# Identity matrix built on the Vector engine, per-segment DRAM views, and straight-line emission of the engine queues

A Trainium2 kernel in Tile, reviewed for correctness before it was run.

## The reference

~~~python
import numpy as np
def setup_inputs():
    batch, m, k, n = 16, 512, 1024, 768
    return {
        "x": np.random.randn(batch, m, k).astype(np.float32),
        "weight": np.random.randn(k, n).astype(np.float32),
        "sub_value": np.random.randn(batch, m, n).astype(np.float32),
    }
def reference(x: np.ndarray, weight: np.ndarray, sub_value: np.ndarray) -> np.ndarray:
    return (np.matmul(x, weight) - sub_value).astype(np.float32)
import numpy as _np_drawn
_drawn = setup_inputs
def setup_inputs():
    _np_drawn.random.seed(147538502)
    return _drawn()
~~~

## The kernel before

This version passed the check below.

~~~python
from contextlib import ExitStack
import concourse.bass as bass
import concourse.tile as tile
from concourse import bass_utils, mybir
from concourse._compat import with_exitstack
from concourse.ordered_engine_set import OrderedEngineSet
P = 128
Q = 32
F32 = mybir.dt.float32
F16 = mybir.dt.float16
S = 8
NX, NSO = 16, 32
N16, NXT, NPT, NPO = 4, 4, 2, 3
N16P, NXTP = 2, 1
TA = 2
CA = 2
LEAD_DVE = 7
LEAD_TURN = 5
EARLY = 4
PER = 6
HEAD = 3
ON_DVE = frozenset(range(10, 60, 6))
NEAR = 140
HEAD_SLOT = None
LOOP = (4, 6, 10)
TRANSFERS = [
    ('x', 0, 1), ('w', 0, 1), ('x', 1, 1), ('w', 1, 1), ('x', 2, 1), ('w', 2, 1),
    ('x', 3, 2), ('w', 3, 1), ('s', 0, 1), ('x', 5, 3), ('s', 1, 3), ('x', 8, 4),
    ('s', 4, 4), ('x', 12, 4), ('s', 8, 8), ('x', 16, 2), ('x', 18, 6), ('s', 16, 8),
    ('x', 24, 8), ('o', 0, 8), ('s', 24, 8), ('x', 32, 8), ('s', 32, 8), ('x', 40, 8),
    ('o', 8, 8), ('o', 16, 8), ('s', 40, 8), ('x', 48, 8), ('s', 48, 8), ('x', 56, 8),
    ('o', 24, 8), ('o', 32, 8), ('s', 56, 8), ('o', 40, 8), ('o', 48, 8), ('o', 56, 5),
    ('o', 61, 2), ('o', 63, 1),
]
class Queue:
    def __init__(self, nc, engine):
        self.nc, self.engine, self.ops, self.seen = nc, engine, [], {}
    def add(self, make, waits=(), then=None, always=False):
        need = []
        for sem, value in waits:
            if value > 0 and (always or self.seen.get(sem.name, 0) < value):
                self.seen[sem.name] = value
                need.append((sem, value))
        self.ops.append((make, need, then))
    def emit(self, ops, value=lambda sem, v: v, after=lambda sem: None):
        for make, need, then in ops:
            for sem, v in need[:-1]:
                self.engine.wait_ge(sem, value(sem, v))
                after(sem)
            ins = make()
            if need:
                sem, v = need[-1]
                ins.wait_op(sem, value(sem, v), "sem-ge")
                after(sem)
            if then:
                ins.then_inc(*then)
    def emit_loop(self, bodies):
        first, second = bodies[0], bodies[1]
        sems, firsts, steps = {}, {}, {}
        for one in bodies:
            assert [[s.name for s, _ in n] for _, n, _ in one] == [[s.name for s, _ in n] for _, n, _ in first]
        for make, need, then in first:
            for sem, v in need:
                sems[sem.name] = sem
                firsts.setdefault(sem.name, []).append(v)
        later = {}
        for make, need, then in second:
            for sem, v in need:
                later.setdefault(sem.name, []).append(v)
        grow = {s: later[s][0] - firsts[s][0] for s in firsts}
        for n, one in enumerate(bodies):
            at = {s: iter(v) for s, v in firsts.items()}
            for _, need, _ in one:
                for sem, v in need:
                    assert v == next(at[sem.name]) + n * grow[sem.name]
        for s, v in firsts.items():
            steps[s] = [b - a for a, b in zip(v, v[1:] + [v[0] + grow[s]])]
        regs = {s: self.engine.alloc_register(f"at_{s}") for s in sems}
        for s, r in regs.items():
            self.engine.reg_mov(r, firsts[s][0])
        left = {s: iter(v) for s, v in steps.items()}
        def after(sem):
            step = next(left[sem.name])
            if step:
                self.engine.reg_add(regs[sem.name], regs[sem.name], step)
        with self.nc.Fori(0, len(bodies), engines=OrderedEngineSet([self.engine.engine]), head_slot=HEAD_SLOT):
            self.emit(first, value=lambda sem, v: regs[sem.name], after=after)
@with_exitstack
def kernel_body(
    ctx: ExitStack,
    tc: tile.TileContext,
    x: bass.AP,
    weight: bass.AP,
    sub_value: bass.AP,
    out: bass.AP,
):
    nc = tc.nc
    x_flat = x.flatten_outer_dims()
    sub_flat = sub_value.flatten_outer_dims()
    out_flat = out.flatten_outer_dims()
    M_TOT, K = x_flat.shape
    _, N = weight.shape
    n_mt = M_TOT // P
    NS = N // 2
    KW = K // 2
    n_c = KW // P
    x_s = x_flat.rearrange("(s p j) k -> s p j k", p=P, j=S)
    sub_s = sub_flat.rearrange("(s p j) n -> s p j n", p=P, j=S)
    out_s = out_flat.rearrange("(s p j) n -> s p j n", p=P, j=S)
    w_c = weight.rearrange("(c p r) n -> c p r n", p=P, r=2)
    section = ctx.enter_context(ExitStack())
    section.enter_context(tc.tile_critical(no_gpsimd_drain=True))
    def sbuf(name, shape, dtype):
        return ctx.enter_context(nc.sbuf_tensor(name, shape, dtype)).ap()
    def psum(name, shape, dtype):
        return ctx.enter_context(nc.psum_tensor(name, shape, dtype)).ap()
    ident = sbuf("ident", [P, P], F32)
    w_sb = sbuf("w_sb", [P, n_c, 2, N], F16)
    x_ring = sbuf("x_ring", [P, NX, K], F32)
    so_ring = sbuf("so_ring", [P, NSO, N], F32)
    x16_b = sbuf("x16_b", [P, N16, K], F16)
    xt_b = sbuf("xt_b", [P, NXT, K], F16)
    x16p_b = sbuf("x16p_b", [P, N16P, 2, K], F16)
    xtp_b = sbuf("xtp_b", [P, NXTP, 2, K], F16)
    idle_w = sbuf("idle_w", [P, P], F16)
    stub = sbuf("stub", [P, 2], F16)
    mark = sbuf("mark", [P, 1], F32)
    idle_x = sbuf("idle_x", [P, 512], F16)
    pt_b = psum("pt_b", [P, NPT, K], F16)
    po_b = psum("po_b", [P, NPO, 2, 512], F32)
    counter = {}
    for name in ("ident", "idle", "w", "cast", "evac", "pair", "turn", "mul", "finish"):
        counter[name] = tc.alloc_semaphore(name)
    so_far = dict.fromkeys(counter, 0)
    def count(name):
        so_far[name] += 1
        return (counter[name], 1)
    sp, pe = Queue(nc, nc.sync), Queue(nc, nc.tensor)
    act, dve, pool = Queue(nc, nc.scalar), Queue(nc, nc.vector), Queue(nc, nc.gpsimd)
    pool.add(lambda: nc.gpsimd.memset(idle_w, 0.0), then=count("idle"))
    pool.add(lambda: nc.gpsimd.memset(idle_x, 0.0), then=count("idle"))
    pool.add(lambda: nc.gpsimd.memset(ident, 0.0), then=count("ident"))
    pool.add(lambda: nc.gpsimd.affine_select(
        out=ident, in_=ident, compare_op=mybir.AluOpType.not_equal, fill=1.0, base=0,
        pattern=[[-1, P]], channel_multiplier=1,
    ), waits=[(counter["ident"], 1)], then=count("ident"))
    ready = (counter["pair"], counter["evac"])
    def loaded_matmul(out, weights, moving, start, stop):
        with nc.discard():
            full = nc.tensor.matmul(out, weights, moving, start=start, stop=stop).ins
        return nc.tensor.add_instruction(mybir.InstMatmult(
            name=nc.get_next_instruction_name(), engine=full.engine, ins=list(full.ins), outs=list(full.outs),
            start_tensor_calc=full.start_tensor_calc, stop_tensor_calc=full.stop_tensor_calc,
            tile_size=full.tile_size, tile_position=full.tile_position, ldweights=False,
        ))
    landed = {}
    cast_at, evac_at, pair_at, turn_at, mul_at, finish_at, w_at = {}, {}, {}, {}, {}, {}, {}
    slot = {}
    used = dict.fromkeys(("x16", "xt", "x16p", "xtp", "pt", "po"), 0)
    holder = {}
    def take(pool_name, n, mi):
        b = used[pool_name] % n
        used[pool_name] += 1
        slot[pool_name, mi] = b
        before = holder.get((pool_name, b))
        holder[pool_name, b] = mi
        return b, before
    todo = list(TRANSFERS)
    done = {"w": set(), "x": set(), "s": set(), "o": set(), "cast": set(), "finish": set()}
    staged = {}
    lanes = []
    of_x, of_s, of_o = {}, {}, {}
    known = set()
    def lane(tag):
        for one in lanes:
            if one["tags"] <= known:
                break
        else:
            one = {"sem": tc.alloc_semaphore(f"lane{len(lanes)}"), "value": 0, "tags": set()}
            lanes.append(one)
        one["value"] += 16
        one["tags"].add(tag)
        return one["sem"], one["value"]
    def issue():
        nonlocal known
        while todo:
            kind, at, n = todo[0]
            span = set(range(at, at + n))
            old = {t - NX if kind == "x" else t - NSO for t in span}
            need, by = {
                "w": (set(), "o"),
                "x": ({t for t in old if t >= 0}, "cast"),
                "s": ({t for t in old if t >= 0}, "o"),
                "o": (span, "finish"),
            }[kind]
            if not need <= done[by]:
                return
            todo.pop(0)
            done[kind] |= span
            if kind == "w":
                first = NSO - 2 * (n_c - at)
                st = so_ring[:, first : first + 2]
                sem, value = lane((kind, at))
                sp.add(lambda st=st, at=at: nc.sync.dma_start(out=st, in_=w_c[at]), then=(sem, 16))
                for r in range(2):
                    dve.add(
                        lambda at=at, r=r, st=st: nc.vector.tensor_copy(out=w_sb[:, at, r], in_=st[:, r]),
                        waits=[(sem, value)], then=count("w"),
                    )
                    staged[first + r] = so_far["w"]
                w_at[at] = so_far["w"]
                continue
            ring, size, view = {
                "x": (x_ring, NX, x_s), "s": (so_ring, NSO, sub_s), "o": (so_ring, NSO, out_s)
            }[kind]
            here = ring[:, at % size : at % size + n]
            there = view[at // S][:, at % S : at % S + n]
            waits = []
            if kind == "x" and need:
                waits.append((counter["cast"], max(cast_at[t] for t in need)))
                last = max(need, key=lambda t: cast_at[t])
                known |= {tag for t, tag in of_x.items() if t in cast_at and cast_at[t] <= cast_at[last]}
            if kind == "s":
                for t in need:
                    waits.append(landed["o", t])
                    known.add(of_o[t])
                for t in span:
                    if t % NSO in staged:
                        waits.append((counter["w"], staged.pop(t % NSO)))
                        known |= {("w", c) for c in w_at if w_at[c] <= waits[-1][1]}
            if kind == "o":
                waits.append((counter["finish"], max(finish_at[t] for t in need)))
                known |= {of_s[t] for t in finish_at if finish_at[t] <= max(finish_at[u] for u in need)}
            sem, value = lane((kind, at))
            for t in span:
                landed[kind, t] = (sem, value)
                {"x": of_x, "s": of_s, "o": of_o}[kind][t] = (kind, at)
            if kind == "o":
                here, there = there, here
            sp.add(lambda here=here, there=there: nc.sync.dma_start(out=here, in_=there), waits, (sem, 16))
    def cast(mi):
        assert mi in done["x"]
        done["cast"].add(mi)
        x_in = x_ring[:, mi % NX]
        first = mi - mi % 2
        waits = [landed["x", mi]]
        if first in ON_DVE:
            if mi == first:
                b, before = take("x16p", N16P, mi)
                if before is not None:
                    waits.append((counter["pair"], pair_at[before]))
            to = x16p_b[:, slot["x16p", first], mi - first]
        else:
            b, before = take("x16", N16, mi)
            if before is not None:
                waits.append((counter["turn"], turn_at[before]))
            to = x16_b[:, b]
        act.add(lambda: nc.scalar.copy(out=to, in_=x_in), waits, count("cast"))
        cast_at[mi] = so_far["cast"]
        issue()
    def transposes(mi):
        def one(c):
            def f():
                waits = []
                if c == 0:
                    b, before = take("pt", NPT, mi)
                    waits.append((counter["cast"], cast_at[mi]))
                    if before is not None:
                        waits.append((counter["evac"], evac_at[before]))
                b = slot["pt", mi]
                words = pt_b[:, b].bitcast(F32)[:, c * P : (c + 1) * P]
                from_ = x16_b[:, slot["x16", mi]].bitcast(F32)[:, c * P : (c + 1) * P]
                last = c == n_c - 1
                pe.add(lambda: nc.tensor.transpose(words, from_, ident), waits, count("turn") if last else None)
                if last:
                    turn_at[mi] = so_far["turn"]
                    waits = [(counter["turn"], turn_at[mi])]
                    if mi - mi % 2 == EARLY:
                        if mi == EARLY:
                            take("xtp", NXTP, mi)
                        to = xtp_b[:, slot["xtp", EARLY], mi - EARLY]
                    else:
                        d, before = take("xt", NXT, mi)
                        if before is not None:
                            waits.append((counter["mul"], mul_at[before]))
                        to = xt_b[:, d]
                    act.add(lambda: nc.scalar.copy(out=to, in_=pt_b[:, b]), waits, count("evac"))
                    evac_at[mi] = so_far["evac"]
            return f
        return [one(c) for c in range(n_c)]
    def transposes_dve(mi):
        x16 = x16p_b[:, slot["x16p", mi]].bitcast(F32).rearrange("p j (c q) -> p (j c) q", c=n_c)
        blocks = [(a, b) for a in range(P // Q) for b in range(P // Q)]
        def one(n, a, b):
            def f():
                waits = []
                if n == 0:
                    d, before = take("xtp", NXTP, mi)
                    waits.append((counter["cast"], cast_at[mi + 1]))
                    if before is not None:
                        waits.append((counter["mul"], mul_at[before + 1]))
                xt = xtp_b[:, slot["xtp", mi]].bitcast(F32).rearrange("p j (c m) -> p (j c) m", c=n_c)
                last = n == len(blocks) - 1
                dve.add(lambda: nc.vector.transpose(
                    xt[b * Q : (b + 1) * Q, :, a * Q : (a + 1) * Q],
                    x16[a * Q : (a + 1) * Q, :, b * Q : (b + 1) * Q],
                ), waits, count("pair") if last else None)
                if last:
                    pair_at[mi] = so_far["pair"]
            return f
        return [one(n, a, b) for n, (a, b) in enumerate(blocks)]
    def matmuls(mi, c):
        first = mi - mi % 2
        on_dve = first in ON_DVE or first == EARLY
        waits = []
        if c == 0:
            b, before = take("po", NPO, mi)
            if on_dve:
                waits.append((counter["pair"], pair_at[first]))
            if not on_dve:
                waits.append((counter["evac"], evac_at[mi]))
            elif mi == first:
                waits.append((counter["evac"], evac_at[mi + 1 if mi == EARLY else mi - 1]))
            if before is not None:
                waits.append((counter["finish"], finish_at[before]))
        if mi < HEAD:
            waits.append((counter["w"], w_at[c]))
        xt = xtp_b[:, slot["xtp", first], mi - first] if on_dve else xt_b[:, slot["xt", mi]]
        po = po_b[:, slot["po", mi]]
        for r in range(2):
            weights = xt[:, 2 * P * c + r : 2 * P * (c + 1) : 2]
            pe.add(lambda weights=weights: nc.tensor.ldweights(weights, tile_position=(0, 0)), [w for w in waits if w[0] in ready])
            waits = [w for w in waits if w[0] not in ready]
            for h in range(2):
                last = c == n_c - 1 and r == 1 and h == 1
                pe.add(lambda r=r, h=h, weights=weights: loaded_matmul(
                    po[:, h, :NS],
                    weights,
                    w_sb[:, c, r, h * NS : (h + 1) * NS],
                    start=(c == 0 and r == 0),
                    stop=(c == n_c - 1 and r == 1),
                ), waits, count("mul") if last else None)
                waits = []
        if c == n_c - 1:
            mul_at[mi] = so_far["mul"]
    def finish(mi):
        assert mi in done["s"]
        done["finish"].add(mi)
        o = so_ring[:, mi % NSO].rearrange("p (h n) -> p h n", h=2)
        po = po_b[:, slot["po", mi]]
        dve.add(lambda: nc.vector.tensor_tensor(
            out=o, in0=po[:, :, :NS], in1=o, op=mybir.AluOpType.subtract
        ), [landed["s", mi], (counter["mul"], mul_at[mi])], count("finish"))
        finish_at[mi] = so_far["finish"]
        issue()
    issue()
    def idle(n):
        pe.add(lambda: nc.tensor.ldweights(idle_w, tile_position=(0, 0)), [(counter["idle"], 2)])
        for _ in range(n):
            pe.add(lambda: loaded_matmul(po_b[:, NPO - 1, 0], idle_w, idle_x, start=True, stop=True))
    def lead(mi):
        return LEAD_DVE if mi - mi % 2 in ON_DVE else TA + CA
    def transpose_tile(mi):
        for f in transposes(mi):
            f()
    idle(13)
    cast(0)
    pe.add(lambda: loaded_matmul(po_b[:, NPO - 1, 0], idle_w, idle_x, start=True, stop=True), [(counter["ident"], 2)])
    transpose_tile(0)
    idle(5)
    matmuls(0, 0)
    cast(1)
    transpose_tile(1)
    idle(4)
    matmuls(0, 1)
    matmuls(1, 0)
    matmuls(1, 1)
    cast(2)
    transpose_tile(2)
    idle(3)
    matmuls(0, 2)
    matmuls(1, 2)
    for c in range(3):
        matmuls(2, c)
    cast(3)
    transpose_tile(3)
    for mi in range(HEAD):
        matmuls(mi, 3)
        finish(mi)
    cast(HEAD + 1)
    transpose_tile(HEAD + 1)
    ahead = HEAD + TA
    if EARLY is not None:
        cast(HEAD + 2)
        tr = transposes(HEAD + 2)
        for c in range(n_c):
            matmuls(HEAD, c)
            for f in tr[2 * c : 2 * c + 2] if c < 2 else []:
                f()
        finish(HEAD)
        ahead += 1
    if EARLY is not None:
        pool.add(lambda: nc.gpsimd.memset(mark, 0.0), [(counter["evac"], evac_at[EARLY + 1])], count("pair"))
        pair_at[EARLY] = so_far["pair"]
    for mi in range(ahead, n_mt):
        if mi - lead(mi) <= HEAD:
            cast(mi)
    waiting = []
    marks = {}
    for mi in range(HEAD + (EARLY is not None), n_mt):
        marks[mi] = len(pe.ops)
        if LOOP and mi >= LOOP[0] and (mi - LOOP[0]) % LOOP[1] == 0 and mi <= LOOP[0] + LOOP[1] * LOOP[2]:
            pe.seen.clear()
        t = mi + TA
        tr = transposes(t) if ahead <= t < n_mt and t - t % 2 not in ON_DVE else []
        for c in range(n_c):
            matmuls(mi, c)
            if tr:
                tr[c]()
        for t in range(max(mi, ahead), n_mt + 2 * (EARLY is not None)):
            if t - (lead(t) if t < n_mt else LEAD_DVE) == mi:
                cast(t) if t < n_mt else act.add(
                    lambda t=t: nc.scalar.copy(out=stub[:, t - n_mt : t - n_mt + 1], in_=ident[:, :1]), [(counter["ident"], 2)], count("cast")
                )
        finish(mi)
        if mi + LEAD_TURN in ON_DVE:
            waiting += transposes_dve(mi + LEAD_TURN)
        for f in waiting[:PER]:
            f()
        del waiting[:PER]
    assert not todo
    marks[n_mt] = len(pe.ops)
    engines = OrderedEngineSet([mybir.EngineType.PE, mybir.EngineType.DVE, mybir.EngineType.Activation])
    for q in (sp, pool):
        q.emit(q.ops)
    turn = nc.alloc_registers("turn", engines=engines)
    nc.regs_mov(turn, 0)
    nc.br("turn_head", engines=engines)
    with nc.body("turn_head", valid_engines=engines):
        nc.br_cmp(turn, 0, on_true="past", on_false="work", comp_op="IS_EQ", engines=engines)
    with nc.body("work", valid_engines=engines):
        act.emit(act.ops)
        dve.emit(dve.ops[:NEAR])
        first, size, times = LOOP
        pe.emit(pe.ops[: marks[first]])
        ends = [marks[first + size * n] for n in range(times + 1)]
        pe.emit_loop([pe.ops[a:b] for a, b in zip(ends, ends[1:])])
        pe.emit(pe.ops[ends[-1] :])
        nc.br("past", engines=engines)
    with nc.body("past", valid_engines=engines):
        nc.regs_alu(turn, turn, 1, op=mybir.AluOpType.add)
        nc.br_cmp(turn, 2, on_true="turn_head", on_false="rest", comp_op="IS_LT", engines=engines)
    nc.switch_bb("rest")
    dve.emit(dve.ops[NEAR:])
    left = [one for one in lanes if not one["tags"] <= known]
    last = next(one for one in left if of_o[n_mt - 1] in one["tags"])
    for one in left:
        if one is not last:
            nc.sync.wait_ge(one["sem"], one["value"])
    section.close()
    with tc.tile_critical(sync_engine=mybir.EngineType.SP, no_gpsimd_drain=True):
        nc.sync.wait_ge(last["sem"], last["value"])
_INS = ['x', 'weight', 'sub_value']
_OUTS = [((16, 512, 768), 'float32')]
def kernel(**inputs):
    import numpy as _np
    import concourse.bacc as _bacc
    import concourse.tile as _tile
    from concourse import mybir as _mybir
    from concourse.bass_utils import run_bass_kernel_spmd as _run
    nc = _bacc.Bacc("TRN2", target_bir_lowering=False, num_devices=1)
    arrays, args = {}, []
    for name in _INS:
        a = _np.ascontiguousarray(inputs[name])
        if a.dtype.kind in "iu":
            a = a.astype(_np.int64)
        arrays[f"in_{name}_dram"] = a
        args.append(nc.dram_tensor(f"in_{name}_dram", a.shape, _mybir.dt.from_np(a.dtype), kind="ExternalInput").ap())
    for i, (shape, dtype) in enumerate(_OUTS):
        dt = _mybir.dt.from_np(_np.dtype(dtype))
        args.append(nc.dram_tensor(f"out_{i}_dram", shape, dt, kind="ExternalOutput").ap())
    with _tile.TileContext(nc) as tc:
        kernel_body(tc, *args)
    r = _run(nc, [arrays], core_ids=[0])
    got = tuple(r.results[0][f"out_{i}_dram"] for i in range(len(_OUTS)))
    return got[0]
~~~

## The change

The kernel computes `x @ weight - sub_value` with hand-placed semaphores on five queues. This version builds the transpose identity on the Vector engine: a running count along each row is compared with its 32×32 transpose, so GPSIMD no longer needs `affine_select`. DRAM views now come from a `SEGMENTS` table through `view(flat, at, n)`. The two-turn branch structure around the compute queues is dropped: SP, Pool, ACT and DVE are emitted straight, and only PE keeps its `Fori` loop.

~~~diff
--- before.py
+++ after.py
@@ -7,9 +7,9 @@
 P = 128
 Q = 32
 F32 = mybir.dt.float32
 F16 = mybir.dt.float16
-S = 8
+SEGMENTS = [(at, 8) for at in range(0, 64, 8)]
 NX, NSO = 16, 32
 N16, NXT, NPT, NPO = 4, 4, 2, 3
 N16P, NXTP = 2, 1
 TA = 2
@@ -19,9 +19,8 @@
 EARLY = 4
 PER = 6
 HEAD = 3
 ON_DVE = frozenset(range(10, 60, 6))
-NEAR = 140
 HEAD_SLOT = None
 LOOP = (4, 6, 10)
 TRANSFERS = [
     ('x', 0, 1), ('w', 0, 1), ('x', 1, 1), ('w', 1, 1), ('x', 2, 1), ('w', 2, 1),
@@ -103,19 +102,24 @@
     n_mt = M_TOT // P
     NS = N // 2
     KW = K // 2
     n_c = KW // P
-    x_s = x_flat.rearrange("(s p j) k -> s p j k", p=P, j=S)
-    sub_s = sub_flat.rearrange("(s p j) n -> s p j n", p=P, j=S)
-    out_s = out_flat.rearrange("(s p j) n -> s p j n", p=P, j=S)
+    def view(flat, at, n):
+        first, size = next(one for one in SEGMENTS if one[0] <= at < sum(one))
+        assert at + n <= first + size
+        rows = flat[first * P : (first + size) * P].rearrange("(p j) c -> p j c", p=P, j=size)
+        return rows[:, at - first : at - first + n]
     w_c = weight.rearrange("(c p r) n -> c p r n", p=P, r=2)
     section = ctx.enter_context(ExitStack())
     section.enter_context(tc.tile_critical(no_gpsimd_drain=True))
     def sbuf(name, shape, dtype):
         return ctx.enter_context(nc.sbuf_tensor(name, shape, dtype)).ap()
     def psum(name, shape, dtype):
         return ctx.enter_context(nc.psum_tensor(name, shape, dtype)).ap()
     ident = sbuf("ident", [P, P], F32)
+    ones = sbuf("ones", [P, Q], F32)
+    along = sbuf("along", [P, Q], F32)
+    across = sbuf("across", [P, Q], F32)
     w_sb = sbuf("w_sb", [P, n_c, 2, N], F16)
     x_ring = sbuf("x_ring", [P, NX, K], F32)
     so_ring = sbuf("so_ring", [P, NSO, N], F32)
     x16_b = sbuf("x16_b", [P, N16, K], F16)
@@ -138,13 +142,20 @@
     sp, pe = Queue(nc, nc.sync), Queue(nc, nc.tensor)
     act, dve, pool = Queue(nc, nc.scalar), Queue(nc, nc.vector), Queue(nc, nc.gpsimd)
     pool.add(lambda: nc.gpsimd.memset(idle_w, 0.0), then=count("idle"))
     pool.add(lambda: nc.gpsimd.memset(idle_x, 0.0), then=count("idle"))
-    pool.add(lambda: nc.gpsimd.memset(ident, 0.0), then=count("ident"))
-    pool.add(lambda: nc.gpsimd.affine_select(
-        out=ident, in_=ident, compare_op=mybir.AluOpType.not_equal, fill=1.0, base=0,
-        pattern=[[-1, P]], channel_multiplier=1,
+    dve.add(lambda: nc.vector.memset(ones, 1.0), then=count("ident"))
+    dve.add(lambda: nc.vector.memset(ident, 0.0), then=count("ident"))
+    dve.add(lambda: nc.vector.tensor_tensor_scan(
+        out=along, data0=ones, data1=ones, initial=0.0, op0=mybir.AluOpType.mult, op1=mybir.AluOpType.add,
     ), waits=[(counter["ident"], 1)], then=count("ident"))
+    dve.add(lambda: nc.vector.transpose(across, along), waits=[(counter["ident"], 3)], then=count("ident"))
+    for a in range(P // Q):
+        here = slice(a * Q, (a + 1) * Q)
+        dve.add(lambda here=here: nc.vector.tensor_tensor(
+            out=ident[here, here], in0=along[here], in1=across[here], op=mybir.AluOpType.is_equal,
+        ), waits=[(counter["ident"], 4)], then=count("ident"))
+    made = so_far["ident"]
     ready = (counter["pair"], counter["evac"])
     def loaded_matmul(out, weights, moving, start, stop):
         with nc.discard():
             full = nc.tensor.matmul(out, weights, moving, start=start, stop=stop).ins
@@ -209,13 +220,13 @@
                     )
                     staged[first + r] = so_far["w"]
                 w_at[at] = so_far["w"]
                 continue
-            ring, size, view = {
-                "x": (x_ring, NX, x_s), "s": (so_ring, NSO, sub_s), "o": (so_ring, NSO, out_s)
+            ring, size, flat = {
+                "x": (x_ring, NX, x_flat), "s": (so_ring, NSO, sub_flat), "o": (so_ring, NSO, out_flat)
             }[kind]
             here = ring[:, at % size : at % size + n]
-            there = view[at // S][:, at % S : at % S + n]
+            there = view(flat, at, n)
             waits = []
             if kind == "x" and need:
                 waits.append((counter["cast"], max(cast_at[t] for t in need)))
                 last = max(need, key=lambda t: cast_at[t])
@@ -364,9 +375,9 @@
         for f in transposes(mi):
             f()
     idle(13)
     cast(0)
-    pe.add(lambda: loaded_matmul(po_b[:, NPO - 1, 0], idle_w, idle_x, start=True, stop=True), [(counter["ident"], 2)])
+    pe.add(lambda: loaded_matmul(po_b[:, NPO - 1, 0], idle_w, idle_x, start=True, stop=True), [(counter["ident"], made)])
     transpose_tile(0)
     idle(5)
     matmuls(0, 0)
     cast(1)
@@ -419,9 +430,9 @@
                 tr[c]()
         for t in range(max(mi, ahead), n_mt + 2 * (EARLY is not None)):
             if t - (lead(t) if t < n_mt else LEAD_DVE) == mi:
                 cast(t) if t < n_mt else act.add(
-                    lambda t=t: nc.scalar.copy(out=stub[:, t - n_mt : t - n_mt + 1], in_=ident[:, :1]), [(counter["ident"], 2)], count("cast")
+                    lambda t=t: nc.scalar.copy(out=stub[:, t - n_mt : t - n_mt + 1], in_=ident[:, :1]), [(counter["ident"], made)], count("cast")
                 )
         finish(mi)
         if mi + LEAD_TURN in ON_DVE:
             waiting += transposes_dve(mi + LEAD_TURN)
@@ -429,30 +440,15 @@
             f()
         del waiting[:PER]
     assert not todo
     marks[n_mt] = len(pe.ops)
-    engines = OrderedEngineSet([mybir.EngineType.PE, mybir.EngineType.DVE, mybir.EngineType.Activation])
-    for q in (sp, pool):
+    for q in (sp, pool, act, dve):
         q.emit(q.ops)
-    turn = nc.alloc_registers("turn", engines=engines)
-    nc.regs_mov(turn, 0)
-    nc.br("turn_head", engines=engines)
-    with nc.body("turn_head", valid_engines=engines):
-        nc.br_cmp(turn, 0, on_true="past", on_false="work", comp_op="IS_EQ", engines=engines)
-    with nc.body("work", valid_engines=engines):
-        act.emit(act.ops)
-        dve.emit(dve.ops[:NEAR])
-        first, size, times = LOOP
-        pe.emit(pe.ops[: marks[first]])
-        ends = [marks[first + size * n] for n in range(times + 1)]
-        pe.emit_loop([pe.ops[a:b] for a, b in zip(ends, ends[1:])])
-        pe.emit(pe.ops[ends[-1] :])
-        nc.br("past", engines=engines)
-    with nc.body("past", valid_engines=engines):
-        nc.regs_alu(turn, turn, 1, op=mybir.AluOpType.add)
-        nc.br_cmp(turn, 2, on_true="turn_head", on_false="rest", comp_op="IS_LT", engines=engines)
-    nc.switch_bb("rest")
-    dve.emit(dve.ops[NEAR:])
+    first, size, times = LOOP
+    pe.emit(pe.ops[: marks[first]])
+    ends = [marks[first + size * n] for n in range(times + 1)]
+    pe.emit_loop([pe.ops[a:b] for a, b in zip(ends, ends[1:])])
+    pe.emit(pe.ops[ends[-1] :])
     left = [one for one in lanes if not one["tags"] <= known]
     last = next(one for one in left if of_o[n_mt - 1] in one["tags"])
     for one in left:
         if one is not last:
~~~

## The check

The check is the build for the chip, then a run in the instruction-level simulator with its race detector on. The run must end, and the outputs must be finite and agree with the reference within bounds. The ways it can end:

A. it passes
B. a data race: two accesses to the same memory (SBUF, PSUM or DRAM) that nothing orders, a PSUM bank conflict among them
C. a semaphore race: a wait that different increments can meet, or an increment or clear that is not ordered with a wait and can change what the wait sees
D. deadlock or hang: instructions wait on each other for ever, whether the build finds the cycle, the simulator stops, or the run times out
E. NaN or inf turns up in an output or on the way
F. wrong values: finite, but they differ from the reference by more than the check allows
G. a read of memory that was never written or still holds another tile's data, or an access out of bounds
H. the build refuses the kernel: no space, an operand or instruction that the hardware rules do not allow, or a check of the builder such as low-precision accumulation
I. the chip stops the program with an error

## The review, before the run

**Identity values.** `tensor_tensor_scan` with data 1, data 1, initial 0, mult then add gives `along[p, q] = q + 1`, that is 1 to 32 in every row. `nc.vector.transpose(across, along)` works on [128, 32]. The Trainium skill's VectorE page says this transpose handles independent 32×32 blocks, so each quadrant gets `across[32a+i, j] = i + 1`. `is_equal` then gives 1.0 exactly where q = i, and four writes to `ident[here, here]` fill the diagonal blocks. The rest stays 0 from the memset. Small integers in fp32 compare exactly.

**Order inside the identity chain.** The increments of `ident` are:
- `ones` memset: 1
- `ident` memset: 2
- scan: 3
- transpose: 4
- four compares: 5 to 8

All come from DVE, which completes in order, so each value names one instruction. The scan waits for 1 (`ones` written), the transpose for 3 (`along` written) and the first compare for 4. That last wait covers `across` and also the zeroing of `ident`, so the overwrite is ordered. The other three compares lose their wait to the `seen` filter but follow the first in the same queue and touch disjoint blocks. The skill's VectorE page warns that program order alone does not protect a same-engine read after write; every such read here has a semaphore wait.

**Readers of the identity.** PE waits for `made` = 8 on the filler matmul just before `transpose_tile(0)`, and every PE transpose follows it. ACT's first stub copy also waits for 8. No wait for the old value 2 remains.

**Deadlock.** The eight DVE instructions are added before `issue()`, so they stand ahead of the weight copies and wait only on DVE itself. Pool keeps the two `idle` memsets and `mark`, which waits on `evac`.

**Operands.** Both inputs of each compare start in the same quadrant, at 0, 32, 64 or 96. Inputs and outputs are all fp32 SBUF.

**Space.** The large buffers and small tiles came to about 206,600 bytes per partition. Three [P, 32] fp32 tiles add 384, for about 206,984. The skill's SBUF page gives about 208 KiB usable, or 212,992.

**Views.** For `at` in segment `first = 8s`, `flat[first*P:(first+8)*P]` rearranged `"(p j) c -> p j c"` gives row `1024s + 8p + j`, the same as the old `"(s p j) k"` form. No entry of `TRANSFERS` crosses a multiple of 8: (3,2), (5,3), (18,6), (56,5) and (61,2) all stay inside, so the assertion holds. `issue()` now binds `flat`, so `view` resolves to the outer function. No use of `S`, `x_s`, `sub_s`, `out_s` or `NEAR` remains.

**Emission.** The old structure skipped the work on turn 0, ran it on turn 1 and then left, so the work ran once. Straight emission runs the same per-engine order once. DVE's two slices joined at `NEAR` are now one list. Before, DVE and ACT already passed through the PE-only `Fori` and branched in the block after it, so non-participating engines crossing the loop is proven. SP's final waits now sit in that later block.

**PE loop.** `marks`, `pe.seen.clear()` and the waits in the bodies are untouched. The `ident` wait lies before `marks[4]`. Ten bodies of six tiles cover tiles 4 to 63, and the tail slice is empty.

**Other semaphores.** `pair` still mixes Pool's `mark` with DVE's increments. The first DVE pair follows `finish(5)`, which needs PE past its wait for `pair` 1. PSUM slots and the x and so rings keep their order.

**Least trusted place.** The builder's acceptance of a 128-partition fp32 `nc.vector.transpose` and of the scan's arguments; the earlier version transposed only 32 partitions at a time. After that comes the `Fori` now standing outside an `nc.body`.

Chances: A 88%, B 2%, C 1%, D 2%, E 0.5%, F 2%, G 0.5%, H 3.5%, I 0.5%.

Forecast: A.

## The result

The version passed the check. It also gave the right result on a Trainium2 chip.

## An earlier try

An earlier version of this change deadlocked:

~~~text
DeadlockException: Deadlock detected!
  line 481, in kernel: with _tile.TileContext(nc) as tc:
~~~

From that version to this one:

~~~diff
--- before.py
+++ after.py
@@ -8,7 +8,7 @@
 Q = 32
 F32 = mybir.dt.float32
 F16 = mybir.dt.float16
-S = 8
+SEGMENTS = [(at, 8) for at in range(0, 64, 8)]
 NX, NSO = 16, 32
 N16, NXT, NPT, NPO = 4, 4, 2, 3
 N16P, NXTP = 2, 1
@@ -20,7 +20,6 @@
 PER = 6
 HEAD = 3
 ON_DVE = frozenset(range(10, 60, 6))
-NEAR = 140
 HEAD_SLOT = None
 LOOP = (4, 6, 10)
 TRANSFERS = [
@@ -104,9 +103,11 @@
     NS = N // 2
     KW = K // 2
     n_c = KW // P
-    x_s = x_flat.rearrange("(s p j) k -> s p j k", p=P, j=S)
-    sub_s = sub_flat.rearrange("(s p j) n -> s p j n", p=P, j=S)
-    out_s = out_flat.rearrange("(s p j) n -> s p j n", p=P, j=S)
+    def view(flat, at, n):
+        first, size = next(one for one in SEGMENTS if one[0] <= at < sum(one))
+        assert at + n <= first + size
+        rows = flat[first * P : (first + size) * P].rearrange("(p j) c -> p j c", p=P, j=size)
+        return rows[:, at - first : at - first + n]
     w_c = weight.rearrange("(c p r) n -> c p r n", p=P, r=2)
     section = ctx.enter_context(ExitStack())
     section.enter_context(tc.tile_critical(no_gpsimd_drain=True))
@@ -115,6 +116,9 @@
     def psum(name, shape, dtype):
         return ctx.enter_context(nc.psum_tensor(name, shape, dtype)).ap()
     ident = sbuf("ident", [P, P], F32)
+    ones = sbuf("ones", [P, Q], F32)
+    along = sbuf("along", [P, Q], F32)
+    across = sbuf("across", [P, Q], F32)
     w_sb = sbuf("w_sb", [P, n_c, 2, N], F16)
     x_ring = sbuf("x_ring", [P, NX, K], F32)
     so_ring = sbuf("so_ring", [P, NSO, N], F32)
@@ -139,11 +143,18 @@
     act, dve, pool = Queue(nc, nc.scalar), Queue(nc, nc.vector), Queue(nc, nc.gpsimd)
     pool.add(lambda: nc.gpsimd.memset(idle_w, 0.0), then=count("idle"))
     pool.add(lambda: nc.gpsimd.memset(idle_x, 0.0), then=count("idle"))
-    pool.add(lambda: nc.gpsimd.memset(ident, 0.0), then=count("ident"))
-    pool.add(lambda: nc.gpsimd.affine_select(
-        out=ident, in_=ident, compare_op=mybir.AluOpType.not_equal, fill=1.0, base=0,
-        pattern=[[-1, P]], channel_multiplier=1,
+    dve.add(lambda: nc.vector.memset(ones, 1.0), then=count("ident"))
+    dve.add(lambda: nc.vector.memset(ident, 0.0), then=count("ident"))
+    dve.add(lambda: nc.vector.tensor_tensor_scan(
+        out=along, data0=ones, data1=ones, initial=0.0, op0=mybir.AluOpType.mult, op1=mybir.AluOpType.add,
     ), waits=[(counter["ident"], 1)], then=count("ident"))
+    dve.add(lambda: nc.vector.transpose(across, along), waits=[(counter["ident"], 3)], then=count("ident"))
+    for a in range(P // Q):
+        here = slice(a * Q, (a + 1) * Q)
+        dve.add(lambda here=here: nc.vector.tensor_tensor(
+            out=ident[here, here], in0=along[here], in1=across[here], op=mybir.AluOpType.is_equal,
+        ), waits=[(counter["ident"], 4)], then=count("ident"))
+    made = so_far["ident"]
     ready = (counter["pair"], counter["evac"])
     def loaded_matmul(out, weights, moving, start, stop):
         with nc.discard():
@@ -210,11 +221,11 @@
                     staged[first + r] = so_far["w"]
                 w_at[at] = so_far["w"]
                 continue
-            ring, size, view = {
-                "x": (x_ring, NX, x_s), "s": (so_ring, NSO, sub_s), "o": (so_ring, NSO, out_s)
+            ring, size, flat = {
+                "x": (x_ring, NX, x_flat), "s": (so_ring, NSO, sub_flat), "o": (so_ring, NSO, out_flat)
             }[kind]
             here = ring[:, at % size : at % size + n]
-            there = view[at // S][:, at % S : at % S + n]
+            there = view(flat, at, n)
             waits = []
             if kind == "x" and need:
                 waits.append((counter["cast"], max(cast_at[t] for t in need)))
@@ -365,7 +376,7 @@
             f()
     idle(13)
     cast(0)
-    pe.add(lambda: loaded_matmul(po_b[:, NPO - 1, 0], idle_w, idle_x, start=True, stop=True), [(counter["ident"], 2)])
+    pe.add(lambda: loaded_matmul(po_b[:, NPO - 1, 0], idle_w, idle_x, start=True, stop=True), [(counter["ident"], made)])
     transpose_tile(0)
     idle(5)
     matmuls(0, 0)
@@ -420,7 +431,7 @@
         for t in range(max(mi, ahead), n_mt + 2 * (EARLY is not None)):
             if t - (lead(t) if t < n_mt else LEAD_DVE) == mi:
                 cast(t) if t < n_mt else act.add(
-                    lambda t=t: nc.scalar.copy(out=stub[:, t - n_mt : t - n_mt + 1], in_=ident[:, :1]), [(counter["ident"], 2)], count("cast")
+                    lambda t=t: nc.scalar.copy(out=stub[:, t - n_mt : t - n_mt + 1], in_=ident[:, :1]), [(counter["ident"], made)], count("cast")
                 )
         finish(mi)
         if mi + LEAD_TURN in ON_DVE:
@@ -430,35 +441,21 @@
         del waiting[:PER]
     assert not todo
     marks[n_mt] = len(pe.ops)
-    engines = OrderedEngineSet([mybir.EngineType.PE, mybir.EngineType.DVE, mybir.EngineType.Activation])
-    for q in (sp, pool):
+    for q in (sp, pool, act, dve):
         q.emit(q.ops)
-    turn = nc.alloc_registers("turn", engines=engines)
-    nc.regs_mov(turn, 0)
-    nc.br("turn_head", engines=engines)
-    with nc.body("turn_head", valid_engines=engines):
-        nc.br_cmp(turn, 0, on_true="past", on_false="work", comp_op="IS_EQ", engines=engines)
-    with nc.body("work", valid_engines=engines):
-        act.emit(act.ops)
-        dve.emit(dve.ops[:NEAR])
-        first, size, times = LOOP
-        pe.emit(pe.ops[: marks[first]])
-        ends = [marks[first + size * n] for n in range(times + 1)]
-        pe.emit_loop([pe.ops[a:b] for a, b in zip(ends, ends[1:])])
-        pe.emit(pe.ops[ends[-1] :])
-        nc.br("past", engines=engines)
-    with nc.body("past", valid_engines=engines):
-        nc.regs_alu(turn, turn, 1, op=mybir.AluOpType.add)
-        nc.br_cmp(turn, 2, on_true="turn_head", on_false="rest", comp_op="IS_LT", engines=engines)
-    nc.switch_bb("rest")
-    dve.emit(dve.ops[NEAR:])
+    first, size, times = LOOP
+    pe.emit(pe.ops[: marks[first]])
+    ends = [marks[first + size * n] for n in range(times + 1)]
+    pe.emit_loop([pe.ops[a:b] for a, b in zip(ends, ends[1:])])
+    pe.emit(pe.ops[ends[-1] :])
     left = [one for one in lanes if not one["tags"] <= known]
     last = next(one for one in left if of_o[n_mt - 1] in one["tags"])
     for one in left:
         if one is not last:
             nc.sync.wait_ge(one["sem"], one["value"])
     section.close()
-    nc.sync.wait_ge(last["sem"], last["value"])
+    with tc.tile_critical(sync_engine=mybir.EngineType.SP, no_gpsimd_drain=True):
+        nc.sync.wait_ge(last["sem"], last["value"])
 _INS = ['x', 'weight', 'sub_value']
 _OUTS = [((16, 512, 768), 'float32')]
 def kernel(**inputs):
~~~

## Which parts matter

Each of these was run through the same check:

- the change without its part at lines 368 to 368 (from `pe.add(lambda: loaded_matmul(po_b[:, NPO - 1, 0], idle_w, idle_x, star`) of the kernel before: failed with a data race ("RaceCondition: Single-core race (core 0) / READ(ident) without proper synchronization with prior op WRITE(ident) which is DVE instruction #5, but this READ is only synchronized with DVE instructions through #2. / Prior Instruction I-264 : DVE TensorTensor wait:S[ident]>=4 out=[dt.float32@ident_set:[[128, 32], [1, 32]]] in=[dt.float32@along_set:[[32, 32], [1, 32]], dt.float32@across_set:[[32, 32], [1, 32]]] op=AluOpType.is_equal  update:S[ident]++1")

## Why

The version passed, and the one leave-one-out run shows that PE's new wait value is needed.

**The identity handover.** The counter `ident` now goes to 8, all from DVE: two memsets, the scan, the transpose, then four compares. `made = so_far["ident"]` is read after the last `count("ident")`. PE waits for `made` on the filler matmul just before `transpose_tile(0)`. Every PE transpose that reads `ident` follows in the same in-order queue and carries no `ident` wait of its own. ACT's stub copy waits for `made` too.

Leaving PE's wait at 2 is the small slip, and it was run. In the old code 2 meant that `affine_select` had finished. In the new code 2 means only that `ones` was filled and `ident` was zeroed. The value can still be reached, so nothing hangs. The tool reports a READ of `ident` "only synchronized with DVE instructions through #2", against a write by "DVE instruction #5". Counted in code order, #5 is the first compare, and the printed instruction is a `TensorTensor` with `is_equal` and `wait:S[ident]>=4`. The message as printed does not name the reader. Since ACT's copy still waited for `made`, it must be a PE transpose.

**The chain inside DVE.** The scan waits for 1 (`ones` written), the transpose for 3 (`along` written) and the first compare for 4 (`across` written, `ident` zeroed). The message confirms that the wait for 4 sits on the first compare. The other three compares have theirs filtered out by `seen`, follow in order and write disjoint blocks. Lowering one of these waits by one would drop the semaphore order on a same-engine read. Not run.

**The values.** `along` holds 1 to 32 in each row. `across` holds the row number within its 32-partition block, plus one. `is_equal` gives 1.0 on the diagonal of each block, and the memset leaves 0 elsewhere. The outputs were right in the simulator and on the chip, which agrees with this.

**The views.** For segment `first = 8s`, both forms name DRAM row `1024s + 8p + j`. No transfer crosses a segment, so the assertion never fires.

**Straight emission.** The old branch skipped `work` on turn 0, entered it on turn 1 and then left, so the work ran once. Each queue keeps its order, and the ten loop bodies are the same. The build and the run accept SP, Pool, ACT and DVE passing a PE-only `Fori` outside `nc.body`.

**The last wait.** The earlier try deadlocked, but it holds none of the change described above. Set against the kernel before, the two diffs together leave one difference: that try had a bare `nc.sync.wait_ge(last["sem"], last["value"])` after `section.close()`. The kernel before wraps the line in `tc.tile_critical(sync_engine=mybir.EngineType.SP, no_gpsimd_drain=True)` and passes. In code order, the DMAs that raise this semaphore stand first, inside the first critical section. The wait stands after it. So the wait depends on earlier DMAs, and in the kernel before, wrapping it was enough to avoid the deadlock. The present version keeps the wrapper.

**Not settled.** The exception names only the `TileContext` line, so why the bare wait led to a deadlock is not shown. The present version with a bare last wait was not run, nor was ACT's wait left at 2.

## On a chip

The result says this version also gave the right result on a Trainium2 chip, so correctness there rests on that statement. Nothing shown tells how many runs that was, or whether dropping the branch structure changed the speed. The waits on 1, 3 and 4 inside DVE guard the same-engine hazard that the review quotes, which a single good run would not by itself rule out.

## The review in hindsight

The forecast was right. The deciding step was listing the eight increments and then checking both readers: "No wait for the old value 2 remains." The run with the PE wait left at 2 failed with a race on exactly that point.

The review also worked out correctly that the first compare carries the wait for 4. The tool text shows the same.

Its least trusted places, the 128-partition transpose, the scan's arguments and the `Fori` outside `nc.body`, were fair doubts that the build settled.

One thin spot: of SP's final waits the review says only which block they sit in, and it does not discuss the separate `tile_critical` around the wait on `last`. The change does not touch those lines, so the forecast did not suffer, but the earlier try shows that the wrapper matters.

## What to carry to other kernels

When the producer of a shared buffer is rewritten, recount what each semaphore value now means and look at every reader that waits on a literal. A stale literal that is too low is still reached, so the wait itself does not hang; here the fault showed as a race. Taking the wait value from the counter after the last producer, as `made` does, removes the literal. When a bare final wait on a hand-made semaphore after the critical section ends in a deadlock, try that wait inside a `tc.tile_critical`, as it stands here: the earlier try and the kernel before, which differ only there, gave a deadlock and a pass.
